# A change to a kernel

A Trainium2 kernel in raw Bass. Each change is traced through the code before it is run; then its result is given, and at the end why.

## The inputs

From the reference program:

~~~python
D_MODEL = 1024
BATCH = 1
SEQ = 256
DEPTH = 2
N_EVEN = (DEPTH + 1) // 2
N_ODD = DEPTH // 2
DN_ALPHA = (2.0 * DEPTH) ** 0.25
DN_BETA = (8.0 * DEPTH) ** -0.25
LN_EPS = 1e-5
NEG = -1e30
Q_BLOCK = 128
GM_WIDTH = D_MODEL // 2
GM_GROUPS = 4
GM_GROUP_DIM = GM_WIDTH // GM_GROUPS
GM_CHUNK = 128
MLA_HEADS = 8
MLA_NOPE = 64
MLA_ROPE = 32
MLA_V = 64
MLA_Q_RANK = D_MODEL // 4
MLA_KV_RANK = D_MODEL // 8
ROPE_BASE = 10000.0
AB_IN = 2 * GM_WIDTH + MLA_Q_RANK + MLA_KV_RANK + MLA_ROPE
AB_MIX = GM_WIDTH + MLA_HEADS * MLA_V
AB_SPLITS = (GM_WIDTH, 2 * GM_WIDTH, 2 * GM_WIDTH + MLA_Q_RANK,
             2 * GM_WIDTH + MLA_Q_RANK + MLA_KV_RANK)
NSA_HEADS = 16
NSA_GROUPS = 2
NSA_HPG = NSA_HEADS // NSA_GROUPS
NSA_DH = 64
NSA_CMP_LEN = 32
NSA_CMP_STRIDE = 16
NSA_CMP_HIDDEN = 256
NSA_SEL_LEN = 64
NSA_TOPK = 8
NSA_SEL_QBLOCK = 64
NSA_WINDOW = 512
NSA_BRANCHES = 3
NSA_KV = NSA_GROUPS * NSA_DH
C_MIX = NSA_HEADS * NSA_DH
NSA_FORCE = 1e4
MOE_GROUPS = 4
def setup_inputs(seed=0):
    out = dict(first_inputs(seed))
    for name, value in second_inputs(seed + 1).items():
        if name != "x":
            out[name + "_2"] = value
    return out
def setup_inputs(seed=0):
    import zlib
    import numpy as np
    out = dict(_drawn_inputs(seed))
    spreads = {}
    factors = {'ab_gm_ln_g': 2.713,
     'ab_gm_ln_b': 5.992,
     'ab_mla_q_norm': 4.85,
     'ab_mla_kv_norm': 3.336,
     'c_cmp_pos': 3.599,
     'c_gate_b': 4.971,
     'moe_b_rg': 4.641,
     'moe_b_re': 6.495,
     'q_gain_2': 8.0,
     'k_gain_2': 8.0,
     'conv_b_2': 3.816,
     'ln_g_2': 4.524,
     'ln_b_2': 5.206,
     'beta_attn_2': 5.353,
     'beta_conv_2': 5.39,
     'final_g_2': 2.839}
    for name, (base, spread) in spreads.items():
        noise = np.random.default_rng([zlib.crc32(name.encode()), seed]).standard_normal(out[name].shape)
        drawn = base * np.exp(spread * noise) if base else spread * noise
        out[name] = __import__('jax').numpy.asarray(drawn.astype(out[name].dtype))
    for name, factor in factors.items():
        out[name] = (out[name] * factor).astype(out[name].dtype)
    return out
~~~

## The kernel

This version passes the check below. Parts that the changes do not touch are left out, as marked.

~~~python
import math
from contextlib import ExitStack
import numpy as np
import concourse.bass as bass
from concourse import mybir
F32 = mybir.dt.float32
F32R = mybir.dt.float32r
F16 = mybir.dt.float16
U32 = mybir.dt.uint32
I32 = mybir.dt.int32
ALU = mybir.AluOpType
ACT = mybir.ActivationFunctionType
AX_X = mybir.AxisListType.X
P = 128
SEQ = 256
NT = SEQ // P
D = 1024
KD = D // P
HK = KD // 2
CHUNK = 256
# ... lines 21 to 25 left out
RMS_EPS = 1e-6
DEPTH = 2
# ... lines 28 to 43 left out
QW, KVW, CONV_W, CONV_K = 512, 128, 512, 31
# ... lines 45 to 49 left out
NMOD = 6 * KD
MOD_COLS = UNIT // 2
ENGINES = ("tensor", "vector", "scalar", "gpsimd")
# ... lines 53 to 55 left out
        self.semaphores, self.counts, self.at = {}, {}, {}
# ... lines 57 to 63 left out
        said = (self.semaphore(name), self.counts[name])
# ... lines 65 to 69 left out
    def after(self, *event):
        return (None, 1) if self.counting else self.at[event]
# ... lines 72 to 75 left out
        self.events, self.engine, self.last = events, engine, None
    def mark(self, event, *also):
        self.last = self.events.note(f"{self.engine}_{event[0]}", 1, event, *also)
        return self.last[0], 1
    def step(self):
        self.last = self.events.note(f"{self.engine}_step", 1)
        return self.last[0], 1
# ... lines 83 to 89 left out
    def then_inc(self, *a):
        return self
# ... lines 92 to 97 left out
def bcast(ap, shape):
    return ap.broadcast_to(shape)
def at(parts, *index):
    return parts[0][index], parts[1][index]
def pieces(l, r):
    return (l[0], r[0]), (l[0], r[1]), (l[1], r[0])
def _build(nc, ctx, A, out):
    events = Events(nc, ctx)
    after = events.after
    T, V, S, G = (Done(events, e) for e in ENGINES)
# ... lines 108 to 111 left out
    psum = [ctx.enter_context(nc.psum_tensor(f"bank{i}", [P, BANK], F32)) for i in range(8)]
    WEIGHTS, SPLITS, VECTORS = 5, 5, 2
# ... lines 114 to 117 left out
    all_cols = pair("x_cols", [P, KD, 2 * SEQ])
    x_cols = at(all_cols, slice(None), slice(None), slice(0, SEQ))
    rounded = sb("rounded", [P, 8 * SEQ], F32R)
    ident = sb("ident", [P, P])
    ones = sb("ones", [P, P])
    iota = sb("iota", [P, P])
    small = sb("small", [P, 128])
    mod = [sb(f"mod{l}", [P, NMOD, 2]) for l in range(DEPTH)]
    rope_cos, rope_sin = sb("rope_cos", [P, NT, DH // 2]), sb("rope_sin", [P, NT, DH // 2])
    ARENA = 22672
    arena = sb("arena", [P, ARENA])
    GATES = 2 * D
    gate_rows = [arena[:, i * D:(i + 1) * D] for i in range(2)]
    top = ARENA - VECTORS * D
    vectors = [arena[:, top + i * D:top + (i + 1) * D] for i in range(VECTORS)]
    top -= NT * SEQ
    causal = arena[:, top:top + NT * SEQ].rearrange("p (t k) -> p t k", t=NT)
# ... lines 135 to 141 left out
        def __init__(self, first=0, size=ROOM):
# ... lines 143 to 159 left out
    def tiny(n, *name):
        if name not in smalls:
            if small_top[0] + n > 128:
                small_top[0] = 0
            smalls[name] = small[:, small_top[0]:small_top[0] + n]
            small_top[0] += n
        return smalls[name]
# ... lines 167 to 173 left out
        first, n = sections.get(section, (len(tiles), 0))
# ... lines 175 to 206 left out
    loaded = {}
    def load_once(engine, name, *moves):
        said = None
        for dst, src in moves:
# ... lines 211 to 303 left out
    CTX, X = ("ctx", ctx_rows, 1), ("x", x_rows, 0)
    PEERS = {"both0": (0, (CTX, X)), "x1": (1, (X,))}
# ... lines 306 to 309 left out
    DIAGONALS = [(c, i, min(TAPS, CONV_K - i)) for c in TENSOR_BLOCKS for i in range(0, CONV_K, TAPS)]
# ... lines 311 to 323 left out
    m0, room = Stage(), Room()
# ... lines 325 to 329 left out
    m0.scratch = room([GM_W])
# ... lines 331 to 339 left out
    me, room = Stage(), Room()
# ... lines 341 to 349 left out
    me.silu = [room([2, SEQ]) for _ in range(2)]
# ... lines 351 to 353 left out
    m1, room = Stage(), Room()
# ... lines 355 to 364 left out
    m1.sc, m1.csum, m1.cmax = room([NSA_H, N_CMP]), room([NSA_H]), room([NSA_H])
    m1.pt, m1.factor, m1.part = room([4, P]), room([8]), room([8, DH])
    m1.bufs = attention_buffers(room)
    def q_of(h, ts):
# ... lines 369 to 375 stand in the diff
    qk.flat = [x.rearrange("p t h d -> p t (h d)") for x in qk.qk]
    o_attn_at = [GATES + i * NT * NHEAD * DH for i in range(2)]
# ... lines 378 to 384 stand in the diff
    qk.diagonals = [room([TAPS, P]) for _ in range(2)]
    shared = room.top
    qk.gt = room([2, 2 * SEQ])
    qk.sq, qk.kdup = room([NHEAD, DH]), room([KV_HEADS, 2, DH])
    qk.a1, qk.a2 = room([NHEAD, DH // 2]), room([NHEAD, DH // 2])
    room.top = shared
    qk.bufs = Stage()
# ... lines 392 to 400 stand in the diff
        return 2 * queries + n % 2
    def conv_step(name):
        return 3 if ATTENDS[name][2] == 2 else 2
    TB, STORED, AT_ONCE, FIRST_KEYS = 8, 16, 2, 8
# ... lines 405 to 409 left out
    def peer_buffers(name):
        b, room = Stage(), Room(GATES, ARENA)
# ... lines 412 to 414 left out
        b.cols = at(all_cols, slice(None), slice(None), slice(0, b.T))
        b.act = [room([AT_ONCE, b.T]) for _ in range(3)]
        kept = room.top
# ... lines 418 to 423 stand in the diff
        b.hot2w = [room([2, PEER_K, TB], F16) for _ in range(2)]
# ... lines 425 to 436 left out
        room.top = kept
# ... lines 438 to 456 left out
    def tensor_program(tensor):
# ... lines 458 to 462 left out
        def claim(bank, *tag):
            if bank in holder:
                tensor.wait_ge(*after("read", *holder[bank]))
            holder[bank] = tag
        def product(o, pairs, first=True, last=True):
# ... lines 468 to 472 left out
        def to_cols(rows, n, banks, *tag):
            for j, k0 in enumerate(range(0, n, 2)):
                b = banks[j % len(banks)]
                claim(b, *tag, j)
                for k in range(k0, min(k0 + 2, n)):
                    for t in range(NT):
                        o = psum[b][:, (k - k0) * SEQ + t * P:(k - k0) * SEQ + (t + 1) * P]
                        said = tensor.transpose(o, rows(k, t), ident[:])
                said.then_inc(*T.mark(("filled", *tag, j)))
# ... lines 482 to 526 left out
                    tensor.wait_ge(*after("read", tag, "flips", f))
# ... lines 528 to 541 left out
            tensor.wait_ge(*after("read", "mod", s))
# ... lines 543 to 554 left out
                    tensor.wait_ge(*after("loaded", tile))
# ... lines 556 to 561 left out
                        said.then_inc(*T.mark(("filled", "mod", s), ("weight_used", tile)))
# ... lines 563 to 566 left out
            tensor.wait_ge(*after("read", tag, "cols", KD // 2 - 1))
            for j in range(len(O_CHUNKS)):
                project_rows(x_cols, section, j, CHUNK, 4 + j % 2, tag, "o", j)
        def mixer_0():
            tensor.wait_ge(*after("loaded", "ident"))
            tensor.wait_ge(*after("loaded", "x"))
            x_to_cols("m0 x")
            tensor.wait_ge(*after("read", "m0 x", KD // 2 - 1))
# ... lines 575 to 579 left out
            QD = MLA_H * MLA_D
            for j in range(2):
                tensor.wait_ge(*after("read", "m0 lat", j))
            for tile in (("wq", 0), ("wq", 1), ("wkv",)):
                tensor.wait_ge(*after("loaded", tile))
# ... lines 585 to 619 left out
                    tensor.wait_ge(*after("read", "m0 heads", j, h0))
            tensor.wait_ge(*after("read", "m0 kv", NT - 1, 1))
# ... lines 622 to 625 left out
            tensor.wait_ge(*after("read", f"m0 a{NT - 1}", "values", 0))
# ... lines 627 to 630 left out
            tensor.wait_ge(*after("rows", f"ln1 {layer}"))
            x_to_cols(name, "x")
            tensor.wait_ge(*after("read", name, "x", KD // 2 - 1))
# ... lines 634 to 640 left out
            said.then_inc(*T.mark(("filled", name, "router"), ("split_used", tile)))
# ... lines 642 to 676 left out
        def mixer_1():
            tensor.wait_ge(*after("rows", "ln2 0"))
            x_to_cols("m1 x")
            tensor.wait_ge(*after("read", "m1 x", KD // 2 - 1))
            for j in range(4):
                project_cols(x_cols, "m1 h", j, 4 + j % 2, "m1 q", j)
            tensor.wait_ge(*after("loaded", "swap"))
# ... lines 684 to 710 left out
                    tensor.wait_ge(*after("loaded", tile))
# ... lines 712 to 718 left out
                tensor.wait_ge(*after("read", "m1 hidden", n))
# ... lines 720 to 725 left out
                tensor.wait_ge(*after("loaded", tile))
# ... lines 727 to 736 left out
                said.then_inc(*T.mark(("filled", "m1 cmp", n), ("weight_used", tile)))
            for n, _, _ in CMP:
                tensor.wait_ge(*after("read", "m1 cmp", n))
# ... lines 740 to 758 left out
                    tensor.wait_ge(*after("read", "cmp flips", t, h0))
# ... lines 760 to 771 left out
            tensor.wait_ge(*after("read", "m1", "vw"))
# ... lines 773 to 777 left out
                              lambda h, j: m1.vals[vn][:, j, (h // 8) * DH:(h // 8 + 1) * DH], m1.bufs, beside)
            tensor.wait_ge(*after("m1 out"))
# ... lines 780 to 800 stand in the diff
            section = f"qkv {name}"
            T_full = full * SEQ
            for j, c0 in enumerate(QKV):
                take_chunk(section, j)
                n = full if c0 < QW else len(streams)
                for i in range(n):
                    bank = 4 + (2 * j + i) % 4
                    claim(bank, "qkv", name, j, i)
                    for t in range(NT):
                        ts = slice(i * SEQ + t * P, i * SEQ + (t + 1) * P)
                        said = product3(psum[bank][:, t * CHUNK:(t + 1) * CHUNK],
# ... lines 812 to 817 stand in the diff
                for i in range(2):
                    bank = 4 + 2 * (n % 2) + i
                    claim(bank, what, name, j, i)
# ... lines 821 to 838 left out
                tensor.wait_ge(*after("read", "keys", name, i, t))
                if i < full:
                    tensor.wait_ge(*after("read", "queries", name, i, t))
            turns, convolved = [0], [0]
            def convolve():
                q = convolved[0]
                c, first, n = DIAGONALS[q]
# ... lines 846 to 871 left out
            tensor.wait_ge(*after("conv pool", name))
            tensor.wait_ge(*after("conv", name))
            for c in TENSOR_BLOCKS:
                tensor.wait_ge(*after("read", "conv sum", name, c))
            for i in range(full):
                for t in range(NT):
                    bank = 4 + 2 * i + t
                    claim(bank, "conv rows", name, i, t)
                    for c in range(NC):
# ... lines 881 to 889 stand in the diff
            for j in range(len(O_CHUNKS)):
                take_chunk(section, j)
                for i in range(full):
                    bank = 4 + (2 * j + i) % 4
                    claim(bank, "w_o", name, j, i)
                    for t in range(NT):
                        ts = slice(i * SEQ + t * P, i * SEQ + (t + 1) * P)
                        said = product3(psum[bank][:, t * CHUNK:(t + 1) * CHUNK],
                                        [(at(all_cols, slice(None), k, ts), chunk_parts(section, j, k, slice(0, CHUNK)))
                                         for k in range(KD)])
                    said.then_inc(*T.mark(("filled", "w_o", name, j, i), *(chunk_done(section, j) if i == full - 1 else ())))
# ... lines 901 to 907 stand in the diff
            section = f"pq {name}"
            for j in range(4):
                take_chunk(section, j)
                for i in range(2):
                    o = 4 + (2 * j + i) % 4
                    claim(o, "pq", name, j, i)
# ... lines 914 to 919 stand in the diff
                    for j in range(2, 4):
                        for i in range(2):
                            tensor.wait_ge(*after("read", "pq", name, j, i))
# ... lines 923 to 935 left out
                         ).then_inc(*T.mark(("filled", "u", name, i), ("split_used", tile)))
# ... lines 937 to 1014 left out
    def vector_program(vector):
# ... lines 1016 to 1020 left out
        def then():
            if V.last:
                vector.wait_ge(*V.last)
            return vector
# ... lines 1025 to 1028 left out
        def feed(section, used, unless=()):
            first, n = sections[section]
            fed[0] = max(fed[0], first)
            for i in range(fed[0], min(first + used + SPLITS, first + n)):
                if tiles[i][0] not in unless:
                    split_lo(tiles[i][0])
                fed[0] = i + 1
        def cols_lo(parts, src, event, *hi):
            vector.wait_ge(*after(*hi))
            then().tensor_tensor(parts[1], src, parts[0].bitcast(F32), ALU.subtract).then_inc(*V.mark(event))
# ... lines 1039 to 1042 left out
        def copy_out(dst, src, *tag):
            vector.wait_ge(*after("filled", *tag))
            then().tensor_copy(dst, src).then_inc(*V.mark(("read", *tag)))
        def normalise(dst, src, width, *name):
            n = -(-width // 512)
            w = width // n
            stats, mv, rstd = tiny(6 * n, "stats", *name), tiny(2, "mv", *name), tiny(1, "rstd", *name)
# ... lines 1050 to 1052 left out
            then().tensor_scalar(rstd, mv[:, 1:2], LN_EPS, None, ALU.add).then_inc(*V.mark(("to_root", *name)))
# ... lines 1054 to 1056 left out
        def rms_factor(src, width, scratch, eps, *name):
            r = tiny(1, "rstd", *name)
            ms = tiny(1, "ms", *name)
            then().tensor_tensor_reduce(scratch, src, src, 1.0 / width, 0.0, ALU.mult, ALU.add, ms).then_inc(*V.step())
            then().tensor_scalar(r, ms, eps, None, ALU.add).then_inc(*V.mark(("to_root", *name)))
            vector.wait_ge(*after("root", *name))
            then().reciprocal(r, r).then_inc(*V.step())
            return r
# ... lines 1065 to 1085 left out
        def attention(tag, heads, nk, scale, mask, bufs, finish, beside=lambda: None):
# ... lines 1087 to 1112 left out
                        then().tensor_copy(bufs.prob_t[f % 3], psum[2 + f % 2][:]).then_inc(*V.mark(("read", tag, "flips", f)))
# ... lines 1114 to 1295 left out
        def mixer_1():
# ... lines 1297 to 1314 left out
                        then().tensor_copy(dst[lower, 1, :], psum[4 + i][lower, SEQ:]).then_inc(*V.mark(("read", "m1", n)))
# ... lines 1316 to 1324 left out
            for i, (n, _, _) in enumerate(CMP):
                if i:
                    vector.wait_ge(*after("filled", "m1 hidden", CMP[i - 1][0]))
                src = m1.kv[n].rearrange("p g (m b r) -> p g m b r", b=NS2, r=2)
# ... lines 1329 to 1340 left out
            cmask, sc, csum, cmax = m1.cmask, m1.sc, m1.csum, m1.cmax
# ... lines 1342 to 1370 left out
            for br in range(2):
                for t in range(NT):
                    def finish(h0, ps, sums, *event):
                        then().reciprocal(m1.factor, sums).then_inc(*V.step())
# ... lines 1375 to 1379 left out
                        then().tensor_tensor(o, o, m1.part, ALU.add).then_inc(*V.mark(("m1 out",)))
# ... lines 1381 to 1385 left out
            vector.wait_ge(*after("read", "turn", MOD_STEPS - 1))
# ... lines 1387 to 1420 stand in the diff
                for i in range(full if c0 < QW else len(streams)):
                    ps = psum[4 + (2 * j + i) % 4][:].rearrange("p (t n) -> p t n", t=NT)
                    if j == 1:
                        copy_out(qk.flat[i][:, :, c0:c0 + CHUNK], ps, "qkv", name, j, i)
                    elif j == 2:
                        v0 = KEY_AT[streams[i][0]] // P
                        vector.wait_ge(*after("filled", "qkv", name, j, i))
                        then().tensor_copy(qk.flat[i][:, :, QW:QW + KVW], ps[:, :, 0:KVW]).then_inc(*V.step())
                        then().tensor_copy(val_rows[:, v0:v0 + NT, :], ps[:, :, KVW:]).then_inc(
# ... lines 1430 to 1435 stand in the diff
            tile_before = None
            for n, (i, t) in enumerate(places(name)):
# ... lines 1438 to 1442 left out
                then().tensor_reduce(ms[:, h0:], sq[:, h0:], AX_X, ALU.add).then_inc(*V.step())
                then().tensor_scalar(ms[:, h0:], ms[:, h0:], 1.0 / DH, RMS_EPS, ALU.mult, ALU.add).then_inc(
                    *V.mark(("head_ms", name, n)))
                vector.wait_ge(*after("head_root", name, n))
                then().reciprocal(ms[:, h0:], ms[:, h0:]).then_inc(*V.step())
                then().tensor_tensor(x, x, bcast(ms[:, h0:].unsqueeze(2), [P, nh, DH]), ALU.mult).then_inc(*V.step())
# ... lines 1449 to 1458 left out
                    vector.wait_ge(*after("filled", "keys", name, *tile_before))
# ... lines 1460 to 1476 left out
            def tap_by_vector():
                i, c = tap[0], VECTOR_BLOCK
                w, src, y = qk.cw[:, c, i:i + 1], qk.g[:, c, 0:full, i:i + SEQ], qk.y[:, c, 0:full, :]
                if i == 0:
                    then().tensor_scalar(y, src, w, qk.cw[:, c, CONV_K:], ALU.mult, ALU.add).then_inc(*V.mark(("conv", name)))
                else:
                    then().scalar_tensor_tensor(out=y, in0=src, scalar=w, in1=y, op0=ALU.mult, op1=ALU.add
                                                ).then_inc(*V.mark(("conv", name)))
                tap[0] += 1
            def diagonals():
                q = made[0]
                c, first, n = DIAGONALS[q]
# ... lines 1489 to 1494 left out
            def beside():
                if made[0] < len(DIAGONALS) and turns[0] >= conv_step(name) * made[0]:
                    diagonals()
# ... lines 1498 to 1503 stand in the diff
                    def finish(h0, ps, sums, *event):
                        then().reciprocal(qk.inv, sums).then_inc(*V.step())
# ... lines 1506 to 1511 stand in the diff
                tap_by_vector()
            for c in TENSOR_BLOCKS:
                vector.wait_ge(*after("filled", "conv sum", name, c))
# ... lines 1515 to 1527 stand in the diff
                for t in range(NT):
                    normalise(qk.o_conv[i][:, t, :], qk.o_conv[i][:, t, :], CONV_W, "conv", name, i, t)
            bg, bb = vector_of(f"conv g {name}"), vector_of(f"conv b {name}")
            vector.wait_ge(*after("loaded", f"conv g {name}"))
            vector.wait_ge(*after("loaded", f"conv b {name}"))
            for i in range(full):
                for row, op, event in ((bg, ALU.mult, ("vector_used", f"conv g {name}")), (bb, ALU.add, ("conv_affine", name, i))):
                    also = [("vector_used", f"conv b {name}")] if row is bb and i == full - 1 else []
# ... lines 1536 to 1553 stand in the diff
                    vector.wait_ge(*after("filled", "w_o", name, j, i))
                    then().tensor_tensor(qk.part, psum[4 + (2 * j + i) % 4][:].rearrange("p (t n) -> p t n", t=NT),
                                         bcast(gate_rows[i][:, c0:c0 + cn].unsqueeze(1), [P, NT, cn]), ALU.mult
                                         ).then_inc(*V.mark(("read", "w_o", name, j, i)))
                    r = streams[i][1][:, :, c0:c0 + cn]
                    then().tensor_tensor(r, r, qk.part, ALU.add).then_inc(*V.step())
# ... lines 1560 to 1571 stand in the diff
            now = [0]
            def reached(*what):
# ... lines 1574 to 1702 left out
            def rest(i):
                hi, lo = b.parts[i % b.PARTS]
# ... lines 1705 to 1714 left out
            for t in range(b.NTT):
                rows = streams[t // NT][1]
# ... lines 1717 to 1722 left out
        def final():
            fg, scratch = vector_of("final_g"), Room()([D])
# ... lines 1725 to 1756 left out
    def scalar_program(scalar):
# ... lines 1758 to 1762 left out
        def split_hi(tile):
            scalar.wait_ge(*after("loaded", tile))
# ... lines 1765 to 1767 left out
            scalar.activation(parts_of(tile)[0], shaped(weight_of(tile), tiles[i][1]), ACT.Copy
                              ).then_inc(*S.mark(("split_hi", tile)))
        def feed(section, used):
            first, n = sections[section]
            fed[0] = max(fed[0], first)
            for i in range(fed[0], min(first + used + SPLITS, first + n)):
                split_hi(tiles[i][0])
                fed[0] = i + 1
        def cols_hi(parts, src, *tag):
            scalar.activation(parts[0], src, ACT.Copy).then_inc(*S.mark(("cols_hi", *tag)))
        def rows_to_cols(*tag):
            for j in range(KD // 2):
# ... lines 1780 to 1789 stand in the diff
        def root(*name):
            r = tiny(1, "rstd", *name)
            scalar.wait_ge(*after("to_root", *name))
            scalar.activation(r, r, ACT.Sqrt).then_inc(*S.mark(("root", *name)))
# ... lines 1794 to 1803 left out
        def attention(tag, heads, nk, scale, masked, bufs, beside=lambda: None):
# ... lines 1805 to 1807 left out
            for g in range(n + 2):
                if g < n:
                    b, h0 = g % 2, order[g * hg]
                    src = (bufs.masked[b] if masked else psum[b][:]).rearrange("p (h k) -> p h k", h=hg)
# ... lines 1812 to 1815 left out
                    for i in range(hg):
                        h = h0 + 2 * i
                        said = scalar.activation(pr[:, i, :], src[:, i, :], ACT.Exp, bias=bufs.neg_max[:, h:h + 1],
                                                 scale=1.0 if masked else scale, accum_out=bufs.sums[:, h:h + 1])
# ... lines 1820 to 1901 left out
        def mixer_1():
# ... lines 1903 to 1946 left out
            fed_outputs("m1 o")
            for t in range(NT):
# ... lines 1949 to 1962 stand in the diff
            load_once(scalar, f"beta {name}", (qk.beta, A["beta_t"][l]))
            section = f"qkv {name}"
# ... lines 1965 to 1970 left out
            for n, (i, t) in enumerate(places(name)):
# ... lines 1972 to 1974 left out
                scalar.activation(qk.ms[:, h0:], qk.ms[:, h0:], ACT.Sqrt).then_inc(*S.mark(("head_root", name, n)))
                if n % 2:
                    j = n // 2
                    if j:
                        scalar.wait_ge(*after("conv gated", name, j - 1))
# ... lines 1980 to 1983 left out
                move_out(key_cols[:, :, k0:k0 + P], psum[bank_of_tile(n, False)][:, 0:2 * P].rearrange("p (g t) -> p g t", g=2),
                         ACT.Copy, "keys", name, i, t)
# ... lines 1986 to 1992 stand in the diff
                move_out(qk.o_conv[i][:, 0, :], psum[4 + 2 * i][:, :], ACT.Copy, "conv rows", name, i, 0)
                for t in range(NT):
# ... lines 1995 to 2013 stand in the diff
                feed(f"pq {name}", 2 * j)
                move_out(b.q[:, 2 * j, :], psum[4 + 2 * j % 4][:, 0:b.T], ACT.Copy, "pq", name, j, 0)
            section = f"peer {name}"
            def activate(i):
                scalar.wait_ge(*after("filled", "u", name, i))
                if i >= 3 * AT_ONCE:
                    scalar.wait_ge(*after("stored", "act", name, i // AT_ONCE - 3))
                scalar.activation(b.act[i // AT_ONCE % 3][:, i % AT_ONCE, :], psum[i % 2][:, 0:b.T], ACT.Gelu
                                  ).then_inc(*S.mark(("act", name, i), ("read", "u", name, i)))
# ... lines 2023 to 2027 left out
            def keep_batch(n):
                g, first = divmod(n * TB, STORED)
# ... lines 2030 to 2074 left out
        start("moe1", "m1")
        load_once(scalar, "ctx_2", (ctx_rows[:], A["ctx_2"]))
# ... lines 2077 to 2082 stand in the diff
        peer("both0")
        S.end("peer both0")
# ... lines 2085 to 2093 left out
    def gpsimd_program(gpsimd):
# ... lines 2095 to 2110 left out
        def taps(name):
# ... lines 2112 to 2117 left out
            for i in range(CONV_K):
                w, src, prod = qk.cw[:, c, i:i + 1], qk.g[:, c, 0:full, i:i + SEQ], qk.products[i % 2][:, 0:full, :]
# ... lines 2120 to 2162 left out
    def sync_program(sync):
# ... lines 2164 to 2189 left out
        for i, (tile, moves, is_split) in enumerate(loads):
            if tile[0] == "v":
                read_back(tile[1], tile[2])
            if i >= WEIGHTS:
                old, _, was_split = loads[i - WEIGHTS]
                sync.wait_ge(*after("split" if was_split else "weight_used", old))
            for source, place in moves:
                said = events.note(f"weight_loaded{i % WEIGHTS}", 16, ("loaded", tile))
                sync.dma_start(place(weights[i % WEIGHTS]), source).then_inc(said[0], 16)
        said = events.note("stored", 16)
# ... lines 2200 to 2259 left out
    beta = np.concatenate([a["beta_attn_2"], a["beta_conv_2"]], -1)
# ... lines 2261 to 2278 left out
~~~

## The check

Each version is built for the chip and then run in the instruction-level simulator with its race detector on. The run must end, and the outputs must be finite and agree with the reference within bounds. A version can fail by a data race, a semaphore race, a deadlock, NaN or inf, wrong values, a read of memory that it has not written, or a refusal by the build. The simulator fills memory that was never written with NaN and refuses most reads of bytes that still belong to an earlier tile.

## Change 1, to the kernel above

~~~diff
--- before.py
+++ after.py
@@ -369,7 +369,7 @@
         half = (h % 2) * DH
         return m1.q[half:half + DH, h // 2, ts]
     mc, room = Stage(), Room(GATES, ATTEND_ROOM)
-    mc.diag, mc.normed = room([KD, P]), [room([NT, D]) for _ in range(2)]
+    mc.normed = [room([NT, D]) for _ in range(2)]
     mc.moved = [room([2, SEQ]) for _ in range(2)]
     qk, room = Stage(), Room(GATES, ATTEND_ROOM)
     qk.qk = [room([NT, NHEAD, DH]) for _ in range(2)]
@@ -378,7 +378,9 @@
     qk.o_attn = [arena[:, a:a + NT * QW].rearrange("p (t n) -> p t n", t=NT) for a in o_attn_at]
     qk.o_conv = [room([NT, CONV_W]) for _ in range(2)]
     qk.g = room([NC, 2, SEQ + 2 * PAD])
+    y_at = room.top
     qk.y = room([NC, 2, SEQ])
+    qk.gate_diag = [arena[:, a:a + D].rearrange("p (k m) -> p k m", k=KD) for a in (y_at, y_at + D)]
     qk.q_cols = [room([Q_HEADS // 2, SEQ]) for _ in range(2)]
     qk.cw, qk.beta, qk.ms, qk.inv = room([NC, CONV_K + 1]), room([KD]), room([NHEAD]), room([8])
     qk.products = [room([2, SEQ]) for _ in range(2)]
@@ -392,9 +394,9 @@
     qk.bufs.prob, qk.bufs.prob_t = [room([BANK]) for _ in range(3)], [room([BANK]) for _ in range(3)]
     qk.bufs.neg_max, qk.bufs.sums = room([Q_HEADS]), room([Q_HEADS])
     room.top = shared
-    qk.scratch = room([QW])
+    qk.scratch = causal.rearrange("p t k -> p (t k)")
     qk.moved = [room([2, SEQ]) for _ in range(2)]
-    qk.part = room([NT, CHUNK])
+    qk.part, qk.dump = room([NT, CHUNK]), room([CONV_W])
     def places(name):
         return [(i, t) for i in range(len(ATTENDS[name][1])) for t in range(NT)]
     def bank_of_tile(n, queries):
@@ -418,6 +420,7 @@
         b.slots16 = [room([4, P], F16) for _ in range(2)]
         b.weight = room([P])
         b.stored = [room([PEER_K, STORED]) for _ in range(2)]
+        b.gate_diag = [s.rearrange("p k t -> p (k t)")[:, 0:D].rearrange("p (k m) -> p k m", k=KD) for s in b.stored]
         b.keys16, b.keys16_t = room([TB, PEER_K], F16), room([PEER_K, TB], F16)
         b.hot1 = [room([TB, PEER_K], F16) for _ in range(2)]
         b.hot2 = room([PEER_K, TB], F16)
@@ -780,21 +783,19 @@
             output_projection(lambda k, t: m1.o_rows[:, t, k * P:(k + 1) * P], "m1 o", "m1")
             mods("ln1 1")
             mod_turn(MOD_STEPS - 1)
-        def spread_gate(*tag):
+        def spread_gate(diag, i, *tag):
             tensor.wait_ge(*after("diag", *tag))
             for h in range(2):
-                claim(6 + h, "gate", *tag, h)
-                tensor.matmul(psum[6 + h][:, :], ones[:], mc.diag[:, 4 * h:4 * h + 4, :], start=True, stop=True
+                claim(2 * i + h, "gate", *tag, h)
+                tensor.matmul(psum[2 * i + h][:, :], ones[:], diag[:, 4 * h:4 * h + 4, :], start=True, stop=True
                               ).then_inc(*T.mark(("filled", "gate", *tag, h)))
-        def modulated_cols(stream, *tag):
+        def modulated_cols(i, *tag):
             for t in range(NT):
                 tensor.wait_ge(*after("normed", *tag, t))
-            to_cols(lambda k, t: mc.normed[stream][:, t, k * P:(k + 1) * P], KD, (0, 1, 2, 3), "mc", *tag)
+            to_cols(lambda k, t: mc.normed[i][:, t, k * P:(k + 1) * P], KD, [4 * i + j for j in range(4)], "mc", *tag)
         def attend(name):
             l, streams, full = ATTENDS[name]
             for i, (stream, _, _) in enumerate(streams):
-                if i < full:
-                    spread_gate(name, "a", stream)
                 modulated_cols(i, name, "a", stream)
             for stream, _, _ in streams:
                 tensor.wait_ge(*after("cols", name, "a", stream, KD // 2 - 1))
@@ -812,6 +813,9 @@
                                         [(at(all_cols, slice(None), k, ts), chunk_parts(section, j, k, slice(0, CHUNK)))
                                          for k in range(KD)])
                     said.then_inc(*T.mark(("filled", "qkv", name, j, i), *(chunk_done(section, j) if i == n - 1 else ())))
+                if j == 0:
+                    for i in range(full):
+                        spread_gate(qk.gate_diag[i], i, name, "a", streams[i][0])
             def project(n):
                 j, what = n // 2, ("conv a", "conv gate")[n % 2]
                 take_chunk(section, 3 + n)
@@ -881,9 +885,10 @@
                         said = tensor.transpose(psum[bank][:, c * P:(c + 1) * P], qk.y[:, c, i, t * P:(t + 1) * P], ident[:])
                     said.then_inc(*T.mark(("filled", "conv rows", name, i, t)))
             for i in range(full):
-                tensor.wait_ge(*after("merge normed", name, i))
+                tensor.wait_ge(*after("merge normed", name, "attn", i))
+                tensor.wait_ge(*after("merge normed", name, "conv", i))
                 to_cols(lambda k, t: (qk.o_attn[i][:, t, k * P:(k + 1) * P] if k < QW // P else
-                                      qk.o_conv[i][:, t, k * P - QW:k * P - QW + P]), KD, (0, 1, 2, 3), "merge", name, i)
+                                      qk.o_conv[i][:, t, k * P - QW:k * P - QW + P]), KD, [4 * i + j for j in range(4)], "merge", name, i)
             for i in range(full):
                 tensor.wait_ge(*after("cols", name, "merge", i, KD // 2 - 1))
             section = f"w_o {name}"
@@ -901,7 +906,6 @@
         def peer(name):
             b = pe[name]
             for i, (stream, _, _) in enumerate(PEERS[name][1]):
-                spread_gate(name, "p", stream)
                 modulated_cols(i, name, "p", stream)
             for stream, _, _ in PEERS[name][1]:
                 tensor.wait_ge(*after("cols", name, "p", stream, KD // 2 - 1))
@@ -914,6 +918,9 @@
                     said = product3(psum[o][:, 0:b.T], [(chunk_parts(section, j, k, slice(i * P, (i + 1) * P)),
                                                          at(b.cols, slice(None), k)) for k in range(KD)])
                     said.then_inc(*T.mark(("filled", "pq", name, j, i), *(chunk_done(section, j) if i else ())))
+                if j == 0:
+                    for i, (stream, _, _) in enumerate(PEERS[name][1]):
+                        spread_gate(b.gate_diag[i], i, name, "p", stream)
             tensor.wait_ge(*after("loaded", f"keys {name}"))
             def scores(t, r):
                 if (t, r) == (0, 0):
@@ -1387,34 +1394,50 @@
             for l in range(DEPTH):
                 then().tensor_tensor(mod[l][:], mod[l][:], bcast(b_mod[:, l, :].unsqueeze(2), [P, NMOD, 2]), ALU.add
                                      ).then_inc(*V.step())
-        def spread_gate(gate_row, l, stream, first, *tag):
-            then().tensor_tensor(mc.diag, bcast(ident[:].unsqueeze(1), [P, KD, P]),
-                                 bcast(mod[l][:, first:first + KD, stream].unsqueeze(2), [P, KD, P]), ALU.mult
+        def gate_diagonal(diag, l, number, first, *tag):
+            then().tensor_tensor(diag, bcast(ident[:].unsqueeze(1), [P, KD, P]),
+                                 bcast(mod[l][:, first:first + KD, number].unsqueeze(2), [P, KD, P]), ALU.mult
                                  ).then_inc(*V.mark(("diag", *tag)))
+        def keep_gate(i, *tag):
             for h in range(2):
-                copy_out(gate_row[:, h * 512:(h + 1) * 512], psum[6 + h][:, :], "gate", *tag, h)
-        def modulated_cols(cols, normed, rows, l, shift, stream, *tag):
-            for t in range(NT):
-                r = rms_factor(rows[:, t, :], D, normed[:, t, :], RMS_EPS, "mc", *tag, t)
-                then().tensor_scalar(normed[:, t, :], rows[:, t, :], r, None, ALU.mult).then_inc(*V.mark(("normed", *tag, t)))
-            for j in range(KD // 2):
-                m = mc.moved[j % 2]
-                ps = psum[j][:, :].rearrange("p (k t) -> p k t", t=SEQ)
-                vector.wait_ge(*after("filled", "mc", *tag, j))
-                for i in range(2):
-                    k = 2 * j + i
-                    sc, sh = mod[l][:, shift + KD + k, stream:stream + 1], mod[l][:, shift + k, stream:stream + 1]
-                    then().tensor_scalar(m[:, i, :], ps[:, i, :], sc, sh, ALU.mult, ALU.add).then_inc(
-                        *(V.mark(("read", "mc", *tag, j)) if i else V.step()))
-                cols_lo(at(cols, slice(None), slice(2 * j, 2 * j + 2)), m, ("cols", *tag, j), "cols_hi", *tag, j)
+                copy_out(gate_rows[i][:, h * 512:(h + 1) * 512], psum[2 * i + h][:, :], "gate", *tag, h)
+        def modulate(streams, l, shift, *tag):
+            for i, (stream, rows, _) in enumerate(streams):
+                then().tensor_tensor_reduce(mc.normed[i][:, 0, :], rows[:, 0, :], rows[:, 0, :], 1.0 / D, 0.0, ALU.mult, ALU.add,
+                                            tiny(1, "ms", *tag, stream, 0)).then_inc(*V.step())
+            for i, (stream, rows, _) in enumerate(streams):
+                for t in range(NT):
+                    r, ms = tiny(1, "rstd", "mc", *tag, stream, t), tiny(1, "ms", *tag, stream, t)
+                    if t:
+                        vector.wait_ge(*after("squares", *tag, stream))
+                    then().tensor_scalar(r, ms, 1.0 / D if t else 1.0, RMS_EPS, ALU.mult, ALU.add).then_inc(
+                        *V.mark(("to_root", "mc", *tag, stream, t)))
+                for t in range(NT):
+                    r = tiny(1, "rstd", "mc", *tag, stream, t)
+                    vector.wait_ge(*after("root", "mc", *tag, stream, t))
+                    then().reciprocal(r, r).then_inc(*V.step())
+                    then().tensor_scalar(mc.normed[i][:, t, :], rows[:, t, :], r, None, ALU.mult).then_inc(
+                        *V.mark(("normed", *tag, stream, t)))
+            for i, (stream, _, number) in enumerate(streams):
+                for j in range(KD // 2):
+                    m = mc.moved[j % 2]
+                    ps = psum[4 * i + j][:, :].rearrange("p (k t) -> p k t", t=SEQ)
+                    vector.wait_ge(*after("filled", "mc", *tag, stream, j))
+                    for h in range(2):
+                        k = 2 * j + h
+                        sc, sh = mod[l][:, shift + KD + k, number:number + 1], mod[l][:, shift + k, number:number + 1]
+                        then().tensor_scalar(m[:, h, :], ps[:, h, :], sc, sh, ALU.mult, ALU.add).then_inc(*V.step())
+                    hi, lo = at(all_cols, slice(None), slice(2 * j, 2 * j + 2), slice(i * SEQ, (i + 1) * SEQ))
+                    vector.wait_ge(*after("cols_hi", *tag, stream, j))
+                    then().tensor_tensor(lo, m, hi.bitcast(F32), ALU.subtract).then_inc(
+                        *V.mark(("cols", *tag, stream, j), ("read", "mc", *tag, stream, j)))
         def attend(name):
             l, streams, full = ATTENDS[name]
-            for i, (stream, rows, number) in enumerate(streams):
-                if i < full:
-                    spread_gate(gate_rows[i], l, number, 2 * KD, name, "a", stream)
-                modulated_cols(at(all_cols, slice(None), slice(None), slice(i * SEQ, (i + 1) * SEQ)), mc.normed[i], rows, l, 0,
-                               number, name, "a", stream)
+            modulate(streams, l, 0, name, "a")
             section = f"qkv {name}"
+            feed(section, 0)
+            for i, (stream, _, number) in enumerate(streams[:full]):
+                gate_diagonal(qk.gate_diag[i], l, number, 2 * KD, name, "a", stream)
             then().memset(qk.g, 0.0).then_inc(*V.step())
             for j, c0 in enumerate(QKV):
                 feed(section, 2 * j)
@@ -1430,6 +1453,8 @@
                             *V.mark(("read", "qkv", name, j, i)))
             for i in range(full):
                 vector.wait_ge(*after("read", "qkv", name, 0, i))
+            for i, (stream, _, _) in enumerate(streams[:full]):
+                keep_gate(i, name, "a", stream)
             gains = vector_of(f"gains {name}")
             vector.wait_ge(*after("loaded", f"gains {name}"))
             sq, ms, hf = qk.sq, qk.ms, DH // 2
@@ -1498,6 +1523,11 @@
                 if tap[0] < CONV_K:
                     tap_by_vector()
                 turns[0] += 1
+            def merge_norm(i):
+                for t in range(NT):
+                    src = qk.o_attn[i][:, t, :]
+                    r = rms_factor(src, QW, qk.scratch, RMS_EPS, "merge", "attn", name, i, t)
+                    then().tensor_scalar(src, src, r, None, ALU.mult).then_inc(*V.mark(("merge normed", name, "attn", i)))
             for i in range(full):
                 nk = KEY_AT[streams[i][0]] + SEQ
                 for t in range(NT):
@@ -1506,6 +1536,7 @@
                         then().tensor_tensor(qk.o_attn[i][:, t, :].rearrange("p (h d) -> p h d", h=8), ps,
                                              bcast(qk.inv.unsqueeze(2), [P, 8, DH]), ALU.mult).then_inc(*V.mark(event))
                     attention(f"a{i}{t} {name}", Q_HEADS, nk, DH ** -0.5, None, qk.bufs, finish, beside)
+                merge_norm(i)
             while made[0] < len(DIAGONALS):
                 diagonals()
             while tap[0] < CONV_K:
@@ -1515,13 +1546,6 @@
                 then().tensor_scalar(qk.y[:, c, 0:full, :],
                                      psum[6 + TENSOR_BLOCKS.index(c)][:, 0:full * SEQ].rearrange("p (s t) -> p s t", s=full),
                                      qk.cw[:, c, CONV_K:], None, ALU.add).then_inc(*V.mark(("read", "conv sum", name, c)))
-            def merge_norm(i, src, n):
-                for t in range(NT):
-                    r = rms_factor(src[:, t, :], QW, qk.scratch, RMS_EPS, "merge", n, name, i, t)
-                    then().tensor_scalar(src[:, t, :], src[:, t, :], r, None, ALU.mult).then_inc(
-                        *V.mark(("merge normed", name, i)))
-            for i in range(full):
-                merge_norm(i, qk.o_attn[i], "attn")
             for i in range(full):
                 copy_out(qk.o_conv[i][:, 1, :], psum[4 + 2 * i + 1][:, :], "conv rows", name, i, 1)
                 vector.wait_ge(*after("read", "conv rows", name, i, 0))
@@ -1536,18 +1560,28 @@
                     then().tensor_tensor(qk.o_conv[i], qk.o_conv[i], bcast(row[:, 0:CONV_W].unsqueeze(1), [P, NT, CONV_W]), op
                                          ).then_inc(*V.mark(event, *also))
             for i in range(full):
-                vector.wait_ge(*after("conv silu", name, i))
-                merge_norm(i, qk.o_conv[i], "conv")
+                for t in range(NT):
+                    r, ms = tiny(1, "rstd", "merge", "conv", name, i, t), tiny(1, "ms", "merge", "conv", name, i, t)
+                    vector.wait_ge(*after("conv squares", name, i, t))
+                    then().tensor_scalar(r, ms, 1.0 / CONV_W, RMS_EPS, ALU.mult, ALU.add).then_inc(
+                        *V.mark(("to_root", "merge", "conv", name, i, t)))
+                for t in range(NT):
+                    r, src = tiny(1, "rstd", "merge", "conv", name, i, t), qk.o_conv[i][:, t, :]
+                    vector.wait_ge(*after("root", "merge", "conv", name, i, t))
+                    then().reciprocal(r, r).then_inc(*V.step())
+                    then().tensor_scalar(src, src, r, None, ALU.mult).then_inc(*V.mark(("merge normed", name, "conv", i)))
             vector.wait_ge(*after("loaded", f"beta {name}"))
             for i in range(full):
                 for j in range(KD // 2):
                     m = qk.moved[j % 2]
                     vector.wait_ge(*after("filled", "merge", name, i, j))
-                    then().tensor_tensor(m, psum[j][:, :].rearrange("p (k t) -> p k t", t=SEQ),
+                    then().tensor_tensor(m, psum[4 * i + j][:, :].rearrange("p (k t) -> p k t", t=SEQ),
                                          bcast(qk.beta[:, 2 * j:2 * j + 2].unsqueeze(2), [P, 2, SEQ]), ALU.mult
-                                         ).then_inc(*V.mark(("read", "merge", name, i, j)))
-                    cols_lo(at(all_cols, slice(None), slice(2 * j, 2 * j + 2), slice(i * SEQ, (i + 1) * SEQ)), m,
-                            ("cols", name, "merge", i, j), "cols_hi", name, "merge", i, j)
+                                         ).then_inc(*V.step())
+                    hi, lo = at(all_cols, slice(None), slice(2 * j, 2 * j + 2), slice(i * SEQ, (i + 1) * SEQ))
+                    vector.wait_ge(*after("cols_hi", name, "merge", i, j))
+                    then().tensor_tensor(lo, m, hi.bitcast(F32), ALU.subtract).then_inc(
+                        *V.mark(("cols", name, "merge", i, j), ("read", "merge", name, i, j)))
             for j, (c0, cn) in enumerate(O_CHUNKS):
                 feed(f"w_o {name}", 2 * j)
                 for i in range(full):
@@ -1560,12 +1594,15 @@
         def peer(name):
             b = pe[name]
             l, streams = PEERS[name]
-            for i, (stream, rows, number) in enumerate(streams):
-                spread_gate(gate_rows[i], l, number, 5 * KD, name, "p", stream)
-                modulated_cols(at(all_cols, slice(None), slice(None), slice(i * SEQ, (i + 1) * SEQ)), mc.normed[i], rows, l,
-                               3 * KD, number, name, "p", stream)
+            modulate(streams, l, 3 * KD, name, "p")
+            feed(f"pq {name}", 0)
+            for i, (stream, _, number) in enumerate(streams):
+                gate_diagonal(b.gate_diag[i], l, number, 5 * KD, name, "p", stream)
             for j in range(4):
                 feed(f"pq {name}", 2 * j)
+                if j == 1:
+                    for i, (stream, _, _) in enumerate(streams):
+                        keep_gate(i, name, "p", stream)
                 copy_out(b.q[:, 2 * j + 1, :], psum[4 + (2 * j + 1) % 4][:, 0:b.T], "pq", name, j, 1)
             then().tensor_copy(b.keys16, bcast(iota[:].unsqueeze(1), HOT)).then_inc(*V.step())
             then().tensor_copy(b.keys16_t, bcast(iota[:].unsqueeze(2), HOT_T)).then_inc(*V.mark(("keys16", name)))
@@ -1780,10 +1817,6 @@
                 scalar.wait_ge(*after("filled", *tag, j))
                 cols_hi(at(x_cols, slice(None), slice(2 * j, 2 * j + 2)),
                         psum[j][:, :].rearrange("p (k t) -> p k t", t=SEQ), *tag, j)
-        def moved_to_cols(cols, moved, moved_tag, *tag):
-            for j in range(KD // 2):
-                scalar.wait_ge(*after("read", *moved_tag, j))
-                cols_hi(at(cols, slice(None), slice(2 * j, 2 * j + 2)), moved[j % 2], *tag, j)
         def move_out(dst, src, function, *tag):
             scalar.wait_ge(*after("filled", *tag))
             scalar.activation(dst, src, function).then_inc(*S.mark(("read", *tag)))
@@ -1949,14 +1982,25 @@
                 root("ln1", 1, t)
             mods("ln1 1")
             turn(MOD_STEPS - 1)
-        def modulated_cols(cols, *tag):
-            for t in range(NT):
-                root("mc", *tag, t)
-            moved_to_cols(cols, mc.moved, ("mc", *tag), *tag)
+        def modulate(streams, l, shift, *tag):
+            for i, (stream, rows, _) in enumerate(streams):
+                scalar.activation(mc.normed[i][:, 1, :], rows[:, 1, :], ACT.Square, accum_out=tiny(1, "ms", *tag, stream, 1)
+                                  ).then_inc(*S.mark(("squares", *tag, stream)))
+            for stream, _, _ in streams:
+                for t in range(NT):
+                    root("mc", *tag, stream, t)
+            for i, (stream, _, number) in enumerate(streams):
+                for j in range(KD // 2):
+                    scalar.wait_ge(*after("filled", "mc", *tag, stream, j))
+                    for h in range(2):
+                        k = 2 * j + h
+                        said = scalar.activation(all_cols[0][:, k, i * SEQ:(i + 1) * SEQ], psum[4 * i + j][:, h * SEQ:(h + 1) * SEQ],
+                                                 ACT.Identity, bias=mod[l][:, shift + k, number:number + 1],
+                                                 scale=mod[l][:, shift + KD + k, number:number + 1])
+                    said.then_inc(*S.mark(("cols_hi", *tag, stream, j)))
         def attend(name):
             l, streams, full = ATTENDS[name]
-            for i, (stream, _, _) in enumerate(streams):
-                modulated_cols(at(all_cols, slice(None), slice(None), slice(i * SEQ, (i + 1) * SEQ)), name, "a", stream)
+            modulate(streams, l, 0, name, "a")
             for stream, _, _ in streams:
                 scalar.wait_ge(*after("cols", name, "a", stream, KD // 2 - 1))
             load_once(scalar, f"conv_w {name}", (qk.cw, A["conv_wb_t"][l]))
@@ -1986,7 +2030,6 @@
             for i in range(full):
                 for t in range(NT):
                     attention(f"a{i}{t} {name}", Q_HEADS, KEY_AT[streams[i][0]] + SEQ, DH ** -0.5, False, qk.bufs)
-            for i in range(full):
                 for t in range(NT):
                     root("merge", "attn", name, i, t)
             for i in range(full):
@@ -1995,19 +2038,27 @@
                     root("conv", name, i, t)
             for i in range(full):
                 scalar.wait_ge(*after("conv_affine", name, i))
-                scalar.activation(qk.o_conv[i], qk.o_conv[i], ACT.Silu).then_inc(*S.mark(("conv silu", name, i)))
+                scalar.activation(qk.o_conv[i], qk.o_conv[i], ACT.Silu).then_inc(*S.step())
+                for t in range(NT):
+                    scalar.activation(qk.dump, qk.o_conv[i][:, t, :], ACT.Square, accum_out=tiny(1, "ms", "merge", "conv", name, i, t)
+                                      ).then_inc(*S.mark(("conv squares", name, i, t)))
             for i in range(full):
                 for t in range(NT):
                     root("merge", "conv", name, i, t)
+            scalar.wait_ge(*after("loaded", f"beta {name}"))
             for i in range(full):
-                moved_to_cols(at(all_cols, slice(None), slice(None), slice(i * SEQ, (i + 1) * SEQ)), qk.moved,
-                              ("merge", name, i), name, "merge", i)
+                for j in range(KD // 2):
+                    scalar.wait_ge(*after("filled", "merge", name, i, j))
+                    for h in range(2):
+                        k = 2 * j + h
+                        said = scalar.activation(all_cols[0][:, k, i * SEQ:(i + 1) * SEQ], psum[4 * i + j][:, h * SEQ:(h + 1) * SEQ],
+                                                 ACT.Copy, scale=qk.beta[:, k:k + 1])
+                    said.then_inc(*S.mark(("cols_hi", name, "merge", i, j)))
             fed_outputs(f"w_o {name}")
         def peer(name):
             b = pe[name]
             l, streams = PEERS[name]
-            for i, (stream, _, _) in enumerate(streams):
-                modulated_cols(at(all_cols, slice(None), slice(None), slice(i * SEQ, (i + 1) * SEQ)), name, "p", stream)
+            modulate(streams, l, 3 * KD, name, "p")
             scalar.wait_ge(*after("cols", name, "p", streams[-1][0], KD // 2 - 1))
             load_once(scalar, f"keys {name}", (b.keys, A["peer_keys_t"][l]))
             for j in range(4):
@@ -2077,6 +2128,7 @@
         moe(1)
         S.end("moe1")
         start("attend both0", "moe1")
+        scalar.wait_ge(*after("loaded", "ctx_2"))
         attend("both0")
         S.end("attend both0")
         start("peer both0", "attend both0")
~~~

### Trace

1. Hunks in order:
- `mc.diag` goes; `mc.normed` and `mc.moved` shift down by 1024 words.
- `qk.gate_diag` views two 1024-word pieces of `qk.y`; `qk.scratch` becomes the `causal` bytes; `qk.dump` is added.
- `b.gate_diag` views `b.stored`.
- Tensor: `spread_gate` uses banks `2*i+h` and runs after chunk 0 of qkv or pq; `modulated_cols` and the merge use banks `4*i+j`.
- Vector: `gate_diagonal`, `keep_gate` and `modulate` replace the old helpers; the attention `merge_norm` moves beside the attention; conv norms take squares from ScalarE; the merge reads PSUM directly.
- Scalar: `modulate` squares row tile 1 and writes the high parts from PSUM; attention roots move into the stream loop; Silu is followed by two Squares; the merge uses `scale=qk.beta`; a `ctx_2` wait is added.

2. Attend layout. With `QW + KVW` = 640 columns, `qk.qk` takes 2 x 1280 = 2560 words from GATES. `o_conv` adds 2048 (to 4608) and `g` adds 4*2*(256+30) = 2288 (to 6896, taking PAD as 15). `y` has 4*2*256 = 2048 words, exactly two diagonals. `mc.normed` covers 0..4096 and `mc.moved` 4096..5120. Does the memset of `g` hit a live reader? It overlaps only `moved[1]`, which VectorE alone now uses, and `then()` orders it. The diagonals at 6896.. miss `normed`. TensorE reads them after qkv chunk 0, before the conv projections that any tap depends on. Closed as far as printed; the waits in `taps` are left out.

3. Peer diagonals: `b.stored` is [128,16] = 2048 words, of which 1024 are used. It lies past three `act` buffers of 8*512 words, so beyond `mc`. The lines that place `b.q` and `b.keys` are left out, so an overlap with them cannot be decided. `keys16`, placed right after `stored`, is written before the scores, which suggests the area is free then.

4. Gate banks. Stream 0 uses banks 0 and 1, stream 1 banks 2 and 3. Holders there are `("mc", name, "a", stream, j)`, and vector marks `("read", "mc", *tag, stream, j)` with the same tuple. Chunk 0 of qkv claims 4 and 5, held by stream 1's j 0 and 1. `keep_gate` marks `("read", "gate", name, "a", stream, h)`, matching the claim. No cycle: vector issues the diagonals after `feed(section, 0)`, which needs only `split_hi` from ScalarE, and ScalarE then waits for `cols`, already marked. In the peer, `keep_gate` at j=1 needs spreads issued after chunk 0. Closed.

5. Small columns. Scalar's `tiny(1, "ms", *tag, stream, 1)` and vector's `("ms", *tag, stream, t)` agree at t=1. `root("mc", *tag, stream, t)` matches the `to_root` mark. Vector waits on `squares` before using ms at t=1. Tile 0 is scaled by 1/D in the reduce and then by 1.0; tile 1 by 1/D afterwards. A both-stream modulate takes 8 columns and an attend about 60, so the 128-column ring does not reuse a live one. Values agree.

6. `ctx_2`: ScalarE now reads `rows[:, 1, :]` without waiting for VectorE. The added `scalar.wait_ge(*after("loaded", "ctx_2"))` covers the DMA, and `start(...)` covers the stage before. `mod` is reached through `filled`, which follows vector's `normed`. Closed.

7. Moved norms. `merge_norm(i)` follows stream i's attention, and the scalar roots stand after the same stream's two attentions: orders agree. Scratch must now avoid the live `qk.bufs`, and `causal` lies near the arena top; attend's attention has mask `None`. The tensor merge waits for both the attn and conv names. Closed.

8. PSUM readers in `modulate`. At stream 0, j=0, ScalarE waits `filled` and reads bank 0 with `psum[4 * i + j][:, h * SEQ:(h + 1) * SEQ]`. VectorE waits the same `filled` and runs `tensor_scalar(m[:, h, :], ps[:, h, :], ...)` on bank 0. Is one ordered after the other? The `cols_hi` wait comes only before the subtraction, after both vector reads, so nothing orders them. The same holds at j=3, for stream 1 in bank 7, and in the merge. The Trainium skill's PSUM page says two engines on one bank and quadrant collide, reads against reads included. The removed `moved_to_cols` waited for vector's read and then took the high part from SBUF, so no such pair existed there. Whether the race detector reports a read pair is not stated. The bytes themselves are protected from overwriting, since `read` is marked after both engines.

9. Conv squares on ScalarE. For i=0 the lines are `scalar.activation(qk.o_conv[i], qk.o_conv[i], ACT.Silu).then_inc(*S.step())` and at once `scalar.activation(qk.dump, qk.o_conv[i][:, t, :], ACT.Square, accum_out=...)`. Who waits for the Silu? `S.step()` returns a semaphore and an amount for the increment; it waits for nothing. No `scalar.wait_ge(*S.last)` stands between. Vector gets that wait through `then()`, while these scalar calls are direct. So Square t=0 reads 512 words per partition that Silu may still be writing. Square t=1 reads the tail, which Silu writes last, with only Square t=0 between. The skill's VectorE page measures a same-engine read after write as stale without a semaphore, with a ScalarE accumulator case too. FIFO issue is not completion. In the old code vector waited on `conv silu` before reading; that wait is gone. For stream 1 the shape repeats.

10. `qk.dump` sits at shared+1536..2048, over `prob_t[0]`. ScalarE reaches it after `conv_affine`, which follows `filled` of conv rows, issued by TensorE after its attention products. Tensor readers are finished. The two writes of dump have no wait between them either, though nothing reads it.

11. Remaining operands: activation takes a [P,1] bias and scale from `mod`, and Copy takes `qk.beta` as scale, loaded before use by an explicit wait. Both are per-partition SBUF pointers, as the skill allows. Nothing here is refused.

12. Weighing: addresses, names and banks hold as printed. Three places lack order: the shared-bank reads, met first but only if read pairs are checked, the Silu result read by the next ScalarE instruction with no wait, present on every schedule, and the two writes of `qk.dump`. The forecast is a data race, most surely on `qk.o_conv`.

Verdict before the run: it fails with a data race (chance of passing: 25 in 100).

### Result

The version failed with a data race.

~~~text
PsumBankConflict: PSUM bank conflict (core 0): DVE READ(bank0) and the earlier Activation READ(bank0) both use PSUM bank 0, partitions 0-31, and nothing orders them: the earlier instruction is Activation instruction #798 and engine DVE is only synchronized with Activation instructions through #796.
Prior Instruction I-39685 : ACT Activation out=[dt.float32r@x_cols_hi_set+512:[[4096, 128], [1, 256]]] in=[dt.float32@bank0_set+256:[[512, 128], [1, 256]], dt.float32@mod0_set+3:[[96, 128], [1, 1]], dt.float32@mod0_set+19:[[96, 128], [1, 1]], 0] func=ActivationFunctionType.Identity  update:S[scalar_cols_hi]++1
Current Instruction I-31267 : DVE TensorScalarPtr wait:S[vector_normed]>=4 out=[dt.float32@arena_set+6144:[[22672, 128], [1, 256]]] in=[dt.float32@bank0_set:[[512, 128], [1, 256]], dt.float32@mod0_set+17:[[96, 128], [1, 1]], dt.float32@mod0_set+1:[[96, 128], [1, 1]]] op0=AluOpType.mult reverse0=False op1=AluOpType.add reverse1=False apply_transpose=False is_tensor_scalar_addr=False is_scalar_tensor_tensor=False is_tensor_tensor_scan=False negate_second_output=False  update:S[vector_step]++1
~~~

## Trying a fix

Step 8 found the reported pair. Activation #798 is stream ctx, j=0, h=1 (`bank0`+256), DVE's read is h=0; DVE is ordered only through #796. The `cols_hi` wait must precede both vector reads, likewise in the merge. Step 9's Silu-to-Square gap and step 10's `dump` writes need waits too.

~~~diff
--- before.py
+++ after.py
@@ -1424,4 +1424,5 @@
                     ps = psum[4 * i + j][:, :].rearrange("p (k t) -> p k t", t=SEQ)
                     vector.wait_ge(*after("filled", "mc", *tag, stream, j))
+                    vector.wait_ge(*after("cols_hi", *tag, stream, j))
                     for h in range(2):
                         k = 2 * j + h
@@ -1429,5 +1430,4 @@
                         then().tensor_scalar(m[:, h, :], ps[:, h, :], sc, sh, ALU.mult, ALU.add).then_inc(*V.step())
                     hi, lo = at(all_cols, slice(None), slice(2 * j, 2 * j + 2), slice(i * SEQ, (i + 1) * SEQ))
-                    vector.wait_ge(*after("cols_hi", *tag, stream, j))
                     then().tensor_tensor(lo, m, hi.bitcast(F32), ALU.subtract).then_inc(
                         *V.mark(("cols", *tag, stream, j), ("read", "mc", *tag, stream, j)))
@@ -1576,9 +1576,9 @@
                     m = qk.moved[j % 2]
                     vector.wait_ge(*after("filled", "merge", name, i, j))
+                    vector.wait_ge(*after("cols_hi", name, "merge", i, j))
                     then().tensor_tensor(m, psum[4 * i + j][:, :].rearrange("p (k t) -> p k t", t=SEQ),
                                          bcast(qk.beta[:, 2 * j:2 * j + 2].unsqueeze(2), [P, 2, SEQ]), ALU.mult
                                          ).then_inc(*V.step())
                     hi, lo = at(all_cols, slice(None), slice(2 * j, 2 * j + 2), slice(i * SEQ, (i + 1) * SEQ))
-                    vector.wait_ge(*after("cols_hi", name, "merge", i, j))
                     then().tensor_tensor(lo, m, hi.bitcast(F32), ALU.subtract).then_inc(
                         *V.mark(("cols", name, "merge", i, j), ("read", "merge", name, i, j)))
@@ -2041,4 +2041,5 @@
                 scalar.activation(qk.o_conv[i], qk.o_conv[i], ACT.Silu).then_inc(*S.step())
                 for t in range(NT):
+                    scalar.wait_ge(*S.last)
                     scalar.activation(qk.dump, qk.o_conv[i][:, t, :], ACT.Square, accum_out=tiny(1, "ms", "merge", "conv", name, i, t)
                                       ).then_inc(*S.mark(("conv squares", name, i, t)))
~~~

ScalarE's high parts need only `filled`, so VectorE's earlier wait on `cols_hi` orders each pair of PSUM reads and closes no cycle. The new wait on `S.last` lets Silu finish before the first Square and orders the two writes of `qk.dump`. No buffer or bank moves. The remaining risk is a fault later in the run that this first stop hid, such as an overlap of the peer diagonals or of the `causal` scratch with a buffer in left-out lines. Chance of passing: 70 in 100.

The patched version passed the check.

The run confirms that no fault is left that this check reports; the patched version was not run on a chip. The moved waits cure the fault and give up only the overlap of the two engines' reads of one bank. The waits at Silu and `qk.dump` are not proven, since no run tested them alone. "need only `filled`" is false for the merge: ScalarE also waits for `("loaded", f"beta {name}")`.

## Why change 1 failed

The rule is one engine at a time per PSUM bank and quadrant, even for two reads of different columns. The Trainium skill's PSUM page measures ScalarE-read against VectorE-read raising `PSUM_COLLISION`, with mostly wrong data for the readers, so on a chip these reads can return wrong values when they coincide. Before the change, the wait on VectorE's `read` mark and the high part's source in SBUF kept ScalarE off the bank.

The trace in hindsight. The result settles step 8's doubt: this checker reports read pairs.

Step 12 is false in "most surely on `qk.o_conv`": the message names bank 0 in `modulate`, which comes earlier.

Step 3 is false in "three `act` buffers of 8*512 words, so beyond `mc`": `AT_ONCE` is 2, so for both0 they hold 3*2*512 = 3072 words, less than the 5120 of `mc`. Its closing "suggests" is a guess over left-out lines. Vector's order still helps: its diagonals come after `modulate`, which waited for every transpose.

Step 9's Silu-to-Square gap was real by the skill's rule, though no run reported it.

To carry over. When a change lets ScalarE and VectorE both take data straight from one PSUM bank and quadrant after the same `filled` event, check that the first read of one is ordered after the last read of the other, even where both only read or read different columns.
